# Gate projections moved into the seven-product block scheme, with branch operand preparation interleaved into the scheduled step loop

A Trainium2 kernel in Tile, reviewed for correctness before it was run.

## The reference

~~~python
import math
import jax, jax.numpy as jnp
from jax import lax
import numpy as np
D_MODEL = 1024
BATCH = 1
SEQ = 1024
DEPTH = 1
N_META = 16
BLOCK = 128
META_PAD = BLOCK - N_META
RET_HEADS = 4
RET_DK = D_MODEL // 8
RET_DV = D_MODEL // 4
DIFF_HEADS = 8
DIFF_HD = D_MODEL // 16
DIFF_VD = 2 * DIFF_HD
CONV_WIDTH = D_MODEL
CONV_K = 3
N_BRANCH = 3
BRANCH_W = D_MODEL
D_FF = 4 * D_MODEL
EPS = 1e-6
NEG_INF = -1e30
IN_WIDTHS = (RET_HEADS * RET_DK, RET_HEADS * RET_DK, RET_HEADS * RET_DV, RET_HEADS * RET_DV,
             2 * DIFF_HEADS * DIFF_HD, 2 * DIFF_HEADS * DIFF_HD, DIFF_HEADS * DIFF_VD,
             CONV_WIDTH, CONV_WIDTH, CONV_WIDTH, N_BRANCH * D_MODEL)
D_IN = sum(IN_WIDTHS)
kernel_name = "hybrid_retention_diffattn_shortconv_block"
def rms_norm(x, w):
    xf = x.astype(jnp.float32)
    y = xf * lax.rsqrt(jnp.mean(xf * xf, axis=-1, keepdims=True) + EPS)
    return (y * w.astype(jnp.float32)).astype(x.dtype)
def head_layer_norm(y):
    yf = y.astype(jnp.float32)
    mu = jnp.mean(yf, axis=-1, keepdims=True)
    var = jnp.mean(jnp.square(yf - mu), axis=-1, keepdims=True)
    return ((yf - mu) * lax.rsqrt(var + EPS)).astype(y.dtype)
def pad_front(t, n):
    return jnp.pad(t, [(0, 0), (n, 0)] + [(0, 0)] * (t.ndim - 2))
def column_bounds():
    bounds, start = [], 0
    for w in IN_WIDTHS:
        bounds.append((start, start + w))
        start += w
    return bounds
def retention(q, k, v):
    b = q.shape[0]
    dt = q.dtype
    k = k * (RET_DK ** -0.5)
    q, k, v = (pad_front(t, META_PAD) for t in (q, k, v))
    nc = q.shape[1] // BLOCK
    def chunks(t):
        return t.reshape(b, nc, BLOCK, RET_HEADS, t.shape[-1]).transpose(1, 0, 3, 2, 4)
    log_g = jnp.log1p(-jnp.exp2(-5.0 - jnp.arange(RET_HEADS, dtype=jnp.float32)))
    i = jnp.arange(BLOCK, dtype=jnp.float32)
    dist = i[:, None] - i[None, :]
    intra = jnp.where(dist >= 0, jnp.exp(log_g[:, None, None] * jnp.maximum(dist, 0.0)), 0.0).astype(dt)
    q_decay = jnp.exp(log_g[:, None] * (i + 1.0)).astype(dt)
    k_decay = jnp.exp(log_g[:, None] * (BLOCK - 1.0 - i)).astype(dt)
    s_decay = jnp.exp(log_g * BLOCK).astype(dt)
    def step(state, qkv):
        qc, kc, vc = qkv
        scores = jnp.einsum('bhid,bhjd->bhij', qc, kc) * intra
        out = (jnp.einsum('bhij,bhjv->bhiv', scores, vc)
               + jnp.einsum('bhid,bhdv->bhiv', qc * q_decay[:, :, None], state))
        state = state * s_decay[:, None, None] + jnp.einsum('bhjd,bhjv->bhdv', kc * k_decay[:, :, None], vc)
        return state, out
    s0 = jnp.zeros((b, RET_HEADS, RET_DK, RET_DV), dt)
    _, out = lax.scan(step, s0, (chunks(q), chunks(k), chunks(v)))
    out = out.transpose(1, 0, 3, 2, 4).reshape(b, nc * BLOCK, RET_HEADS, RET_DV)
    return out[:, META_PAD:]
def diff_attention(q, k, v, lam, subln_w, lam_init):
    b = q.shape[0]
    q, k, v = (pad_front(t, META_PAD) for t in (q, k, v))
    p = q.shape[1]
    nb = p // BLOCK
    kt = k.transpose(0, 2, 3, 1, 4)
    vt = v.transpose(0, 2, 1, 3)
    qb = q.reshape(b, nb, BLOCK, DIFF_HEADS, 2, DIFF_HD).transpose(1, 0, 3, 4, 2, 5)
    slopes = jnp.exp2(-8.0 / DIFF_HEADS * (jnp.arange(DIFF_HEADS, dtype=jnp.float32) + 1.0))
    kpos = jnp.arange(p)
    scale = DIFF_HD ** -0.5
    def block(args):
        qblk, bi = args
        qpos = bi * BLOCK + jnp.arange(BLOCK)
        dist = (qpos[:, None] - kpos[None, :]).astype(jnp.float32)
        valid = (dist >= 0) & (kpos[None, :] >= META_PAD)
        logits = (jnp.einsum('bhmqd,bhmkd->bhmqk', qblk, kt, preferred_element_type=jnp.float32) * scale
                  - slopes[:, None, None, None] * dist)
        probs = jax.nn.softmax(jnp.where(valid, logits, NEG_INF), axis=-1)
        attn = probs[:, :, 0] - lam * probs[:, :, 1]
        return jnp.einsum('bhqk,bhkv->bhqv', attn.astype(vt.dtype), vt)
    out = lax.map(block, (qb, jnp.arange(nb)))
    out = out.transpose(1, 0, 3, 2, 4).reshape(b, p, DIFF_HEADS, DIFF_VD)[:, META_PAD:]
    return rms_norm(out, subln_w) * (1.0 - lam_init)
def short_conv(u, w):
    return lax.conv_general_dilated(
        u, w[:, None, :].astype(u.dtype), window_strides=(1,), padding=[(CONV_K - 1, 0)],
        dimension_numbers=('NWC', 'WIO', 'NWC'), feature_group_count=u.shape[-1])
def hybrid_layer(x, layer, norm1_w, w_in, conv_w, lam_vecs, subln_w, w_branch, w_out, norm2_w, w_up, w_down):
    b, l, _ = x.shape
    h = rms_norm(x, norm1_w)
    (rq, rk, rv, rg, dq, dk, dv, cb, cc, cx, gates) = [h @ w_in[:, s:e] for s, e in column_bounds()]
    ret = retention(rq.reshape(b, l, RET_HEADS, RET_DK), rk.reshape(b, l, RET_HEADS, RET_DK),
                    rv.reshape(b, l, RET_HEADS, RET_DV))
    ret = head_layer_norm(ret).reshape(b, l, BRANCH_W) * jax.nn.silu(rg)
    lam_init = 0.8 - 0.6 * math.exp(-0.3 * layer)
    lv = lam_vecs.astype(jnp.float32)
    lam = jnp.exp(jnp.sum(lv[0] * lv[1])) - jnp.exp(jnp.sum(lv[2] * lv[3])) + lam_init
    diff = diff_attention(dq.reshape(b, l, DIFF_HEADS, 2, DIFF_HD), dk.reshape(b, l, DIFF_HEADS, 2, DIFF_HD),
                          dv.reshape(b, l, DIFF_HEADS, DIFF_VD), lam, subln_w, lam_init).reshape(b, l, BRANCH_W)
    conv = cb * short_conv(cc * cx, conv_w)
    g = jax.nn.sigmoid(gates.astype(jnp.float32)).astype(x.dtype).reshape(b, l, N_BRANCH, D_MODEL)
    merged = (g[:, :, 0] * (ret @ w_branch[0]) + g[:, :, 1] * (diff @ w_branch[1])
              + g[:, :, 2] * (conv @ w_branch[2]))
    x = x + merged @ w_out
    u = jnp.square(jax.nn.relu(rms_norm(x, norm2_w) @ w_up))
    return x + u @ w_down
def setup_inputs(seed: int = 0) -> dict:
    key = jax.random.key(seed)
    ks = jax.random.split(key, 13)
    nrm = jax.random.normal
    f32 = jnp.float32
    return {
        "x": nrm(ks[0], (BATCH, SEQ, D_MODEL), f32),
        "meta_tokens": nrm(ks[1], (N_META, D_MODEL), f32),
        "norm1_w": 1.0 + 0.02 * nrm(ks[2], (DEPTH, D_MODEL), f32),
        "w_in": nrm(ks[3], (DEPTH, D_MODEL, D_IN), f32) * D_MODEL ** -0.5,
        "conv_w": nrm(ks[4], (DEPTH, CONV_K, CONV_WIDTH), f32) * CONV_K ** -0.5,
        "diff_lambda": 0.1 * nrm(ks[5], (DEPTH, 4, DIFF_HD), f32),
        "diff_subln_w": 1.0 + 0.02 * nrm(ks[6], (DEPTH, DIFF_VD), f32),
        "w_branch": nrm(ks[7], (DEPTH, N_BRANCH, BRANCH_W, D_MODEL), f32) * BRANCH_W ** -0.5,
        "w_out": nrm(ks[8], (DEPTH, D_MODEL, D_MODEL), f32) * D_MODEL ** -0.5,
        "norm2_w": 1.0 + 0.02 * nrm(ks[9], (DEPTH, D_MODEL), f32),
        "w_up": nrm(ks[10], (DEPTH, D_MODEL, D_FF), f32) * D_MODEL ** -0.5,
        "w_down": nrm(ks[11], (DEPTH, D_FF, D_MODEL), f32) * D_FF ** -0.5,
        "final_norm_w": 1.0 + 0.02 * nrm(ks[12], (D_MODEL,), f32),
    }
def reference(x, meta_tokens, norm1_w, w_in, conv_w, diff_lambda, diff_subln_w, w_branch, w_out,
              norm2_w, w_up, w_down, final_norm_w):
    b = x.shape[0]
    meta = jnp.broadcast_to(meta_tokens.astype(x.dtype)[None], (b, N_META, D_MODEL))
    h = jnp.concatenate([meta, x], axis=1)
    for layer in range(DEPTH):
        h = hybrid_layer(h, layer, norm1_w[layer], w_in[layer], conv_w[layer], diff_lambda[layer],
                         diff_subln_w[layer], w_branch[layer], w_out[layer], norm2_w[layer],
                         w_up[layer], w_down[layer])
    return rms_norm(h[:, N_META:], final_norm_w)
_drawn_inputs = setup_inputs
def setup_inputs(seed=0):
    import zlib
    import numpy as np
    out = dict(_drawn_inputs(seed))
    spreads = {}
    factors = {'diff_subln_w': 7.148, 'norm2_w': 3.545, 'final_norm_w': 2.875}
    for name, (base, spread) in spreads.items():
        noise = np.random.default_rng([zlib.crc32(name.encode()), seed]).standard_normal(out[name].shape)
        drawn = base * np.exp(spread * noise) if base else spread * noise
        out[name] = __import__('jax').numpy.asarray(drawn.astype(out[name].dtype))
    for name, factor in factors.items():
        out[name] = (out[name] * factor).astype(out[name].dtype)
    return out
~~~

## The kernel before

This version passed the check below.

Parts that the change does not touch are left out, as marked.

~~~python
import math
from contextlib import ExitStack, nullcontext
import numpy as np
import concourse.bacc as bacc
import concourse.bass as bass
import concourse.tile as tile
from concourse import mybir
from concourse._compat import with_exitstack
from concourse.bass_utils import run_bass_kernel_spmd
F32 = mybir.dt.float32
F32R = mybir.dt.float32r
I32 = mybir.dt.int32
AF = mybir.ActivationFunctionType
ALU = mybir.AluOpType
P = 128
D = 1024
SEQ = 1024
META = 16
T = SEQ + META
KT = D // P
FF = 4 * D
EPS = 1e-6
NEG = -1e30
LAM_INIT = 0.8 - 0.6 * math.exp(-0.3 * 0)
RH = 4
DH = 8
G_RQ, G_RK, G_RV, G_RG = 0, 4, 8, 16
G_DQ, G_DK, G_DV = 24, 32, 40
G_CB, G_CC, G_CX, G_GATE = 48, 56, 64, 72
CH_ALL = ((0, 348), (348, 346), (694, 346))
CH_TOK = ((META, 512), (META + 512, 512))
CH_CONV = ((META - 2, 342), (META + 340, 342), (META + 682, 342))
V_N1, V_N2, V_FN, V_CONV, V_SUB = 0, 8, 16, 24, 48
R_GK, R_KD, R_KM, R_S, R_S2 = 0, 4, 8, 12, 16
C_Z, C_ID, C_MASK, C_RT = 0, T, T + P, T + 2 * P
C_W = T + 2 * P + 20
SLOTS = {"H": 16, "A": 6, "Q": 4, "B": 4, "S": 2, "C": 8, "t2": 7, "R": 1}
PSB = {"mm": 3, "s": 2, "t": 2, "o": 1}
TCK = dict(schedule_with_timeline_sim=True)
TURNS = ("mm", "s", "t", "mm", "s", "t", "mm")
LOE = (0, 1)
SQP = (2,)
SQL = 0
VL = 2
HP = 0
LAG = 1
POOLF = ((1, 2, 3, 5, 6, 7), (1, 3, 5, 7), (1, 5))
TAIL = ((0, 512), (512, 256), (768, 256))
ATT_WAITS = (0, 0, 1, 1, 1, 2, 2, 2, 1, 1, 2, 2)
RET_WAITS = (2, 1, 2, 1, 2, 1, 2, 1, 2)
# ... lines 51 to 61 left out
def trunk_kernel(ctx: ExitStack, tc, x, w_in, w_branch, w_out, w_up, w_down, w_down2, w_down3, vecs, lam_in, consts, y):
    nc = tc.nc
    PSUM = bass.MemoryType.PSUM
    mixers, gates = ExitStack(), ExitStack()
    cp = ctx.enter_context(tc.tile_pool(name="cp", bufs=1, side="left"))
    sm = mixers.enter_context(tc.tile_pool(name="sm", bufs=6, side="left"))
    ap = mixers.enter_context(tc.tile_pool(name="ap", bufs=1, side="left"))
    sp = mixers.enter_context(tc.tile_pool(name="sp", bufs=1, side="left"))
    xp = gates.enter_context(tc.tile_pool(name="xp", bufs=1, side="right"))
    wp = gates.enter_context(tc.tile_pool(name="wp", bufs=3, side="right"))
    ps = gates.enter_context(tc.tile_pool(name="ps", bufs=1, space=PSUM))
    dp = ctx.enter_context(tc.tile_pool(name="dp", bufs=1, space=bass.MemoryType.DRAM))
    uid = [0]
    def slot(tag, shape, dt=F32):
        uid[0] += 1
        return (xp if tag in ("H", "R", "t2") else sp).tile(shape, dt, tag=tag, bufs=SLOTS[tag], name=f"{tag}{uid[0]}")
    def bank(tag):
        uid[0] += 1
        return ps.tile([P, 512], F32, tag=tag, bufs=PSB[tag], name=f"p{tag}{uid[0]}")
    def small(shape, tag, dt=F32, bufs=4):
        uid[0] += 1
        return sm.tile(shape, dt, tag=tag, bufs=bufs, name=f"{tag}{uid[0]}")
    def dram(shape):
        uid[0] += 1
        return dp.tile(shape, F32, tag=f"d{uid[0]}", name=f"d{uid[0]}")
# ... lines 87 to 90 left out
    cst = ap.tile([P, C_W], F32, name="cst")
    vec = cp.tile([P, 49], F32, name="vec")
    onesr = cp.tile([P, P], F32R, name="onesr")
    epst = cp.tile([P, 1], F32, name="epst")
    wsub = cp.tile([P, 1], F32, name="wsub")
    nlam = cp.tile([P, 1], F32, name="nlam")
    ma = [ap.tile([96, 256], F32R, name=f"ma{i}") for i in range(1)]
    vm = [ap.tile([96, P], F32R, name=f"vm{i}") for i in range(2)]
# ... lines 99 to 108 left out
    for t in ma + vm:
        v.memset(f32(t), 0.0)
    def split(src, hi, lo, eng=None):
        a.copy(out=hi, in_=src)
        (eng or v).tensor_tensor(out=lo, in0=src, in1=f32(hi), op=ALU.subtract)
    HW = D // 2
    last_load = [None]
    def weights(src, tag=None, lo_eng=nc.gpsimd):
        out = []
        with tc.high_priority():
            for z in range(2):
                uid[0] += 1
                raw = wp.tile([P, HW], F32, tag="raw", name=f"raw{uid[0]}")
                last_load[0] = nc.sync.dma_start(out=raw, in_=src[:, z * HW:(z + 1) * HW])
                if tag is None:
                    hi = wp.tile([P, HW], F32R, tag="whi", name=f"whi{uid[0]}")
                    lo = wp.tile([P, HW], F32R, tag="wlo", name=f"wlo{uid[0]}")
# ... lines 126 to 171 left out
    H = [(slot("H", [P, T], F32R), slot("H", [P, T], F32R)) for _ in range(KT)]
    R = slot("R", [P, T])
# ... lines 174 to 222 left out
    dT, cT, rT = (dram([P, KT, SEQ]) for _ in range(3))
    def meta_stack(dst, src, first, scale=None):
        n = src.shape[-1]
        hi_rows = (0, 64) if first else (0, 32)
# ... lines 227 to 244 left out
    def diff_dense(h, out):
# ... lines 246 to 292 left out
        out.append(((q0, q1), (kk0, kk1), vh, vl))
    def diff_attn(h, ops):
        q, kk, vh, vl = ops
        qs = [None]
# ... lines 297 to 420 left out
    def ret_dense(h, out):
# ... lines 422 to 433 left out
        vt = [[slot("C", [P, 4, 256], F32R) for _ in range(2)] for _ in range(2)]
        def turn(z, vf):
            tp = bank("t")
            nc.tensor.transpose(tp[0:META, 0:P], vf[:, 0:META], ident)
# ... lines 438 to 475 left out
    def mm3(out, l, r, start, stop):
        nc.tensor.matmul(out, lhsT=l[0], rhs=r[0], start=start, stop=False)
        nc.tensor.matmul(out, lhsT=l[0], rhs=r[1], start=False, stop=False)
        nc.tensor.matmul(out, lhsT=l[1], rhs=r[0], start=False, stop=stop)
    def ret_core(h, ops, yt):
        q32, k32, vt = ops
        qh = slot("Q", [P, SEQ], F32R)
# ... lines 483 to 516 left out
        yt += [slot("A", [P, SEQ]) for _ in range(2)]
        def turn(c, ysb):
            tp = bank("t")
            for z in range(2):
# ... lines 521 to 525 left out
        for c in range(8):
# ... lines 527 to 543 left out
            if c % 2 == 1:
# ... lines 545 to 553 left out
                it = small([P, 2, 1], "it", dt=I32)
                v.tensor_scalar(out=it, in0=av.bitcast(I32), scalar1=1, scalar2=None, op0=ALU.logical_shift_right)
                v.tensor_scalar(out=it, in0=it, scalar1=-1, scalar2=0x5f3759df, op0=ALU.mult, op1=ALU.add)
                rr = it.bitcast(F32)
                tt = small([P, 2, 1], "tt")
                for _ in range(4):
                    v.tensor_tensor(out=tt, in0=rr, in1=rr, op=ALU.mult)
                    v.scalar_tensor_tensor(out=tt, in0=tt, scalar=-0.5, in1=av, op0=ALU.mult, op1=ALU.mult)
                    v.scalar_tensor_tensor(out=rr, in0=tt, scalar=1.5, in1=rr, op0=ALU.add, op1=ALU.mult)
                v.tensor_scalar(out=rr, in0=rr, scalar1=rt(R_S, h), scalar2=None, op0=ALU.mult)
                for j in range(2):
                    v.tensor_scalar(out=ysb[:, j], in0=ysb[:, j], scalar1=mv[:, j, 0:1], scalar2=rr[:, j],
                                    op0=ALU.subtract, op1=ALU.mult)
                pend.append((c - 1, ysb))
            yield RET_WAITS[1 + c]
            if c % 2 == 0 and pend:
                turn(*pend.pop(0))
        turn(*pend.pop(0))
    def chain(*gens):
        for g in gens:
            yield from g
    def weave(core, fill):
        for n in core:
            for _ in range(n):
                next(fill, None)
        for _ in fill:
            pass
# ... lines 581 to 584 left out
    for h in range(DH):
        ops = box.pop(0)
        nxt = diff_dense(h + 1, box) if h + 1 < DH else ret_dense(0, box)
        weave(diff_attn(h, ops), chain(nxt, conv(h)))
    prev = None
    for h in range(RH):
        for t in late:
            t()
        late.clear()
        ops = box.pop(0)
        yt = []
        fill = []
        if prev is not None:
            fill.append(ret_gate(h - 1, prev))
        if h + 1 < RH:
            fill.append(ret_dense(h + 1, box))
        weave(ret_core(h, ops, yt), chain(*fill))
        prev = yt
    for _ in ret_gate(RH - 1, prev):
        pass
    mixers.close()
    reuse = dict(bufs=1, reuse_waits="tile")
    pa = ctx.enter_context(tc.tile_pool(name="pa", side="left", **reuse))
    mp = ctx.enter_context(tc.tile_pool(name="mp", side="left", **reuse))
    RING = {"raw": 10, "w": 5, "t": 6, "g": 3, "k": 2, "X": 16}
    def half(i):
        return slice(i * 512, (i + 1) * 512)
    def temp(tag, shape, dt=F32):
        uid[0] += 1
        return (mp if tag in ("raw", "w") else mq).tile(shape, dt, tag=tag, bufs=RING[tag], name=f"{tag}{uid[0]}")
    def opnd(first, shape):
        uid[0] += 1
        pool, n = (pa, 8) if first else (pb, 6)
        return pool.tile(shape, F32R, tag="op", bufs=n, name=f"op{uid[0]}")
    ORDER = ("B11", "B21", "T1", "B22", "T2", "T3", "T4")
    PLAIN = {"B11": (0, 0), "B21": (1, 0), "B22": (1, 1)}
    BR = ((2, cT), (1, dT), (0, rT))
    GD = {br: dram([P, KT, SEQ]) for br, _ in BR}
    READY = ORDER[:5]
    TD = {br: {n: dram([P, 2, 4, 512] if n in READY else [P, 4, 512]) for n in ORDER} for br, _ in BR}
    def ready(br, k, n, src):
        w = temp("w", [P, 2, 512], F32R)
        split(src, w[:, 0], w[:, 1])
        nc.gpsimd.dma_start(out=TD[br][n][:, :, k], in_=f32(w))
    def branch_sums(br, k):
        src = dict(BR)[br]
        b = {}
        for z in range(2):
            for j in range(2):
                b[z, j] = temp("raw", [P, 512])
                nc.sync.dma_start(out=b[z, j], in_=src[:, 4 * z + k, half(j)])
        for n, zj in PLAIN.items():
            ready(br, k, n, b[zj])
        t1 = temp("raw", [P, 512])
        v.tensor_tensor(out=t1, in0=b[0, 1], in1=b[0, 0], op=ALU.subtract)
        t3, t2, t4 = b[1, 1], b[0, 0], b[1, 0]
        v.tensor_tensor(out=t3, in0=t3, in1=b[0, 1], op=ALU.subtract)
        v.tensor_tensor(out=t2, in0=t2, in1=t3, op=ALU.add)
        v.tensor_tensor(out=t4, in0=t4, in1=t2, op=ALU.subtract)
        for n, t in (("T3", t3), ("T4", t4)):
            nc.gpsimd.dma_start(out=TD[br][n][:, k], in_=t)
        ready(br, k, "T1", t1)
        ready(br, k, "T2", t2)
    turns[:] = TURNS
    last_sig = None
    SET = {}
    sums_todo = [(br, k) for br, _ in BR for k in range(4)]
    for n, (br, f) in enumerate((br, f) for br, _ in BR for f in range(KT)):
        wt = weights(w_in[G_GATE + br * KT + f], lo_eng=v)
        for c0, w in CH_TOK:
            pt = gemm(wt, H, c0, w)
            gt = slot("t2", [P, 512])
            scaled(gt, pt, c0, w)
            last_sig = a.activation(out=gt, in_=gt, func=AF.Sigmoid)
            nc.gpsimd.dma_start(out=GD[br][:, f, c0 - META:c0 - META + w], in_=gt)
        with tc.issue_after(getattr(last_load[0], "ins", last_load[0])):
            if n % 2 == 1:
                branch_sums(*sums_todo.pop(0))
            if 10 <= n < 18 and n % 2 == 0:
                name = ORDER[(n - 10) // 2]
                SET[name] = [opnd(True, [P, 4, 512]) for _ in range(2)]
                for z in range(2):
                    nc.sync.dma_start(out=f32(SET[name][z]), in_=TD[2][name][:, z])
    gates.close()
    pb = ctx.enter_context(tc.tile_pool(name="pb", side="right", **reuse))
    mq = ctx.enter_context(tc.tile_pool(name="mq", side="right", **reuse))
    p8 = ctx.enter_context(tc.tile_pool(name="p8", space=PSUM, **reuse))
    def acc_bank():
        uid[0] += 1
        return p8.tile([P, 512], F32, tag="b", bufs=8, name=f"pb{uid[0]}")
    LP, LL = 2, 3
    steps = []
    work = {}
    fetch = {}
    soon = {}
    def at(table, s, fn):
        table.setdefault(s, []).append(fn)
    class Quad:
        def __init__(self, srcs, nk, B, use, pre=False):
            self.srcs, self.nk, self.B, self.use, self.pre = srcs, nk, B, use, pre
            self.A = [[None, None] for _ in range(7)]
            self.raw = {}
            self.kept = {}
        def fill(self, i):
            for p in range(2):
                t = temp("raw", [P, 512])[:, 0:self.nk * P]
                nc.sync.dma_start(out=t, in_=self.srcs[p][i])
                self.raw[p, i] = t
        def load(self, i):
            if i < 2:
                self.fill(i)
# ... lines 696 to 698 left out
        def op(self, i, p, src):
            w = temp("w", [P, 2, 512], F32R)[:, :, 0:self.nk * P]
            split(src, w[:, 0], w[:, 1])
            self.A[i][p] = (w[:, 0], w[:, 1])
        def prep(self, i, half):
            r = self.raw
            comb = lambda d, x0, x1, o: v.tensor_tensor(out=d, in0=x0, in1=x1, op=o)
            for p in range(2) if half == 0 else ():
                if i == 2:
                    s1 = r[p, 4] = temp("raw", [P, 512])[:, 0:self.nk * P]
                    comb(s1, r[p, 2], r[p, 3], ALU.add)
                elif i == 3:
                    comb(r[p, 4], r[p, 4], r[p, 0], ALU.subtract)
                    comb(r[p, 1], r[p, 1], r[p, 4], ALU.subtract)
                elif i == 5:
                    comb(r[p, 0], r[p, 0], r[p, 2], ALU.subtract)
            self.op(i, half, r[half, (0, 1, 4, 1, 4, 0, 3)[i]])
        def pe(self, i, p):
            if i == 0:
# ... lines 718 to 721 left out
            more = i >= 3
            w, b, nk = self.A[i][p], self.B[ORDER[i]], self.nk
            for k in range(nk):
                s = slice(k * P, (k + 1) * P)
                first = k == 0 and not more
                nc.tensor.matmul(pt, lhsT=w[0][:, s], rhs=b[0][:, k], start=first, stop=False, skip_group_check=True)
                nc.tensor.matmul(pt, lhsT=w[0][:, s], rhs=b[1][:, k], start=False, stop=False, skip_group_check=True)
                nc.tensor.matmul(pt, lhsT=w[1][:, s], rhs=b[0][:, k], start=False, stop=k == nk - 1, skip_group_check=True)
        def keep(self, pt):
            t = temp("t", [P, 512])
            a.copy(out=t, in_=pt)
            return t
        def copy(self, i, p):
            K = self.kept
# ... lines 736 to 739 left out
            elif i == 5:
                self.add(K["ch", p], K["p5", p])
        def add(self, pt, sb):
            v.tensor_tensor(out=sb, in0=pt, in1=sb, op=ALU.add)
        def evac(self, i, p):
            K = self.kept
            if i == 0:
                K["p1", p] = self.keep(K["ch", p])
            elif i == 1:
                self.add(K["pt", p], K["p1", p])
                self.use(p, 0, 0, K["p1", p])
            elif i == 4:
                self.add(K["pt", p], K["u2", p])
                self.use(p, 0, 1, K["u2", p])
            elif i == 5:
                self.use(p, 1, 1, K["p5", p])
            elif i == 6:
                self.use(p, 1, 0, K["ch", p])
    def open_op(B, name, nk, left):
        if nk == 4:
            B[name] = (opnd(left, [P, 4, 512]), opnd(left, [P, 4, 512]))
        else:
            both = opnd(left, [P, 2, 2, 512])
            B[name] = (both[:, 0], both[:, 1])
    G = nc.gpsimd
    def turn_over(L, B, nk, source, in_parts, left_names):
        def load(name, z):
            if z == 0:
                open_op(B, name, nk, name in left_names)
            G.dma_start(out=f32(B[name][z]), in_=source(name)[:, z])
        whole = []
        for i, name in enumerate(ORDER):
            if name in in_parts:
                for z in range(2):
                    at(fetch, L + i + 1 + z, lambda name=name, z=z: load(name, z))
            else:
                at(fetch, L + i + 1, lambda name=name: whole_load(name))
                whole += [(name, k) for k in range(nk)]
        def whole_load(name):
            open_op(B, name, nk, name in left_names)
            G.dma_start(out=f32(B[name][1]), in_=source(name))
        def split_op(name, k):
            oh, ol = B[name]
            split(f32(ol[:, k]), oh[:, k], ol[:, k])
        n0 = 8 - len(whole) // nk
        turns = [8, 8, 10, 10, 10, 10, 11, 11] if len(whole) == 8 else [n0 + 2 + n // 3 for n in range(len(whole))]
        for n, (name, k) in zip(turns, whole):
            at(work, L + n, lambda name=name, k=k: split_op(name, k))
    def product_step(q, i):
        steps.append((lambda: q.load(i), lambda p: q.prep(i, p), lambda p: q.pe(i, p), lambda p: q.evac(i, p), lambda p: q.copy(i, p)))
    def pairs_of(w, quad):
        return [[w[2 * p + r][:, half(z)] for r in range(2) for z in range(2)] for p in (2 * quad, 2 * quad + 1)]
    M = {}
    FIRST = ORDER[:4]
    SETS = {2: SET, 1: {}, 0: {}}
    for n, (br, _) in enumerate(BR):
        for quad in range(2):
            L = len(steps)
            gt = {}
            def gate_load(r, j, br=br, quad=quad, gt=gt):
                for p in range(2):
                    gt[p, r, j] = temp("g", [P, 512])
                    nc.sync.dma_start(out=gt[p, r, j], in_=GD[br][:, 4 * quad + 2 * p + r, half(j)])
            def use(p, r, j, src, br=br, quad=quad, gt=gt):
                f = 4 * quad + 2 * p + r
                g = gt[p, r, j]
                if br == 2:
                    M[f, j] = temp("X", [P, 512])
                    v.tensor_tensor(out=M[f, j], in0=src, in1=g, op=ALU.mult)
                else:
                    v.tensor_tensor(out=g, in0=src, in1=g, op=ALU.mult)
                    v.tensor_tensor(out=M[f, j], in0=M[f, j], in1=g, op=ALU.add)
            for s, (r, j) in ((-1, (0, 0)), (2, (0, 1)), (4, (1, 1)), (5, (1, 0))):
                at(fetch, L + s, lambda r=r, j=j, fn=gate_load: fn(r, j))
            q = Quad(pairs_of(w_branch[br * KT:(br + 1) * KT], quad), 4, SETS[br], use)
            for i in range(7):
                product_step(q, i)
        if n < 2:
            nxt = BR[n + 1][0]
            turn_over(L, SETS[nxt], 4, lambda name, nxt=nxt: TD[nxt][name], READY, FIRST)
    def last_load(name):
        open_op(SET, name, 4, False)
        if name in READY:
            for z in range(2):
                G.dma_start(out=f32(SET[name][z]), in_=TD[2][name][:, z])
        else:
            G.dma_start(out=f32(SET[name][1]), in_=TD[2][name])
    def last_split(name):
        oh, ol = SET[name]
        for k in range(4):
            split(f32(ol[:, k]), oh[:, k], ol[:, k])
    for i, name in enumerate(ORDER[4:]):
        at(fetch, i, lambda name=name: last_load(name))
        if name not in READY:
            at(work, 2 + i, lambda name=name: last_split(name))
    MO = {}
    KO = (0, 1, 2, 3, 4, 6, 5, 7)
    def merged(f, js):
        if f not in MO:
            MO[f] = opnd(True, [P, 2, SEQ])
        for j in js:
            split(M[f, j], MO[f][:, 0, half(j)], MO[f][:, 1, half(j)])
    for s, todo in ((3, ((0, (0, 1)), (1, (0, 1)))), (4, ((2, (0, 1)), (3, (0, 1)))), (5, ((4, (0,)), (6, (0,)))),
                    (8, ((4, (1,)), (6, (1,)))), (9, ((5, (1,)), (7, (1,))))):
        for f, js in todo:
            at(work, L + s, lambda f=f, js=js: merged(f, js))
    at(soon, L + 7, lambda: [merged(f, (0,)) for f in (5, 7)])
    S0 = len(steps)
    X2 = {}
    xd = dram([P, KT, SEQ])
    xin, sq, acc, R2 = {}, {}, {}, {}
    class Out:
        def __init__(self, j, f):
            self.j, self.f = j, f
            self.w = []
        def load(self):
            self.raw = [temp("raw", [P, 512]) for _ in range(2)]
            for z in range(2):
                nc.sync.dma_start(out=self.raw[z], in_=w_out[self.f][:, half(z)])
        def load_x(self):
            self.x = temp("g", [P, 512])
            nc.sync.dma_start(out=self.x, in_=x[:, self.f, META + self.j * 512:META + self.j * 512 + 512])
        def prep(self, z):
            w = temp("w", [P, 2, 512], F32R)
            split(self.raw[z], w[:, 0], w[:, 1])
            self.w.append(w)
        def pe(self, p):
            if p == 0:
                self.pt = acc_bank()
            for n in range(4 * p, 4 * p + 4):
                k = KO[n]
                wt, s = self.w[k // 4], slice(k % 4 * P, k % 4 * P + P)
                mh, ml = MO[k][:, 0, half(self.j)], MO[k][:, 1, half(self.j)]
                nc.tensor.matmul(self.pt, lhsT=wt[:, 0, s], rhs=mh, start=n == 0, stop=False)
                nc.tensor.matmul(self.pt, lhsT=wt[:, 0, s], rhs=ml, start=False, stop=False)
                nc.tensor.matmul(self.pt, lhsT=wt[:, 1, s], rhs=mh, start=False, stop=n == 7)
        def evac(self, p):
            if p == 0:
                return
            f, j = self.f, self.j
            xc = X2[f, j] = temp("X", [P, 512])
            v.tensor_tensor(out=xc, in0=self.pt, in1=self.x, op=ALU.add)
            if f == 0:
                acc[j] = temp("k", [P, 512])
                a.activation(out=acc[j], in_=xc, func=AF.Square)
            else:
                sq[j] = temp("t", [P, 512])
                a.activation(out=sq[j], in_=xc, func=AF.Square)
                if f < KT - 1:
                    v.tensor_tensor(out=acc[j], in0=acc[j], in1=sq[j], op=ALU.add)
        def store(self):
            G.dma_start(out=xd[:, self.f, half(self.j)], in_=X2[self.f, self.j])
    for j in range(2):
        for f in range(KT):
            o = Out(j, f)
            s = len(steps)
            at(fetch, s - 2, o.load_x)
            at(fetch, s + 1, o.store)
            steps.append((o.load, o.prep, o.pe, o.evac, lambda p: None))
    def token_scale(j):
        ssq = acc_bank()
        nc.tensor.matmul(ssq, lhsT=ones, rhs=acc[j], start=True, stop=False)
        nc.tensor.matmul(ssq, lhsT=ones, rhs=sq[j], start=False, stop=True)
        R2[j] = rstd_from(ssq, D, temp("k", [P, 512]), temp("t", [P, 512]))
    US = {}
    U_LEFT = ORDER[3:]
    def blk(z, j, k):
        return X2[4 * z + k, j]
    def normalise(z, j, k):
        xc = blk(z, j, k)
        f = 4 * z + k
        v.scalar_tensor_tensor(out=xc, in0=xc, scalar=vec[:, V_N2 + f:V_N2 + f + 1], in1=R2[j], op0=ALU.mult, op1=ALU.mult)
    def up_ops(name, src, ks):
        if name not in US:
            open_op(US, name, 4, name in U_LEFT)
        for k in ks:
            split(blk(*src, k), US[name][0][:, k], US[name][1][:, k])
    def up_plain(name, ks):
        for k in ks:
            normalise(*PLAIN[name], k)
        up_ops(name, PLAIN[name], ks)
    def differ(dst, x0, x1, ks=range(4)):
        for k in ks:
            v.tensor_tensor(out=blk(*dst, k), in0=blk(*x0, k), in1=blk(*x1, k), op=ALU.subtract)
    def up_t1(ks):
        for k in ks:
            normalise(0, 1, k)
        differ((0, 1), (0, 1), (0, 0), ks)
        up_ops("T1", (0, 1), ks)
    E0 = len(steps)
    mid = {S0 + 9: lambda: token_scale(0), E0: lambda: token_scale(1)}
    for n, name in enumerate(ORDER[:2]):
        for z in range(2):
            at(work, S0 + 10 + 2 * n + z, lambda name=name, z=z: up_plain(name, (2 * z, 2 * z + 1)))
    def up_norm(name):
        for k in range(4):
            normalise(*PLAIN[name], k)
    for n, fn in ((1, lambda: up_t1((0, 1))), (2, lambda: up_t1((2, 3))), (3, lambda: up_norm("B22")),
                  (4, lambda: up_ops("B22", (1, 1), range(4))), (5, lambda: differ((1, 1), (1, 1), (0, 1))),
                  (6, lambda: up_ops("T2", (1, 1), range(4))), (6, lambda: differ((0, 0), (1, 1), (0, 0))),
                  (7, lambda: up_ops("T3", (0, 0), range(4))), (7, lambda: differ((1, 0), (1, 0), (1, 1))),
                  (8, lambda: up_ops("T4", (1, 0), range(4)))):
        at(work, E0 + n, fn)
    BLOCKS = ((0, 4), (4, 4), (8, 4), (12, 2))
    U_READY = ("B11", "B21")
    U_PARTS = [U_READY if n == 4 else ORDER for _, n in BLOCKS]
    UD = [{name: dram([P, 2, n, 512] if name in U_PARTS[b] else [P, n, 512]) for name in ORDER} for b, (_, n) in enumerate(BLOCKS)]
    UL = [dram([P, 2, SEQ]) for _ in range(4)]
    FIRST_U = ["g", "g", "g", "k"]
    now = [0]
    spare = [0]
    def pick_h():
        spare[0] += 1
        return "gggkk"[spare[0] % 5]
    def up_use(pair):
        U = {}
        def put(dst, src):
            at(fetch, now[0] + 1, lambda: G.dma_start(out=dst, in_=src))
        b = min(pair // 4, 3)
        def in_parts(u, dst):
            h = temp(pick_h() if pair >= 12 else "X", [P, 512])
            split(u, h.bitcast(F32R), u.bitcast(F32R))
            put(dst(0), h)
            put(dst(1), u)
        def store(name, u):
            if name in U_PARTS[b]:
                in_parts(u, lambda z: UD[b][name][:, z, pair - 4 * b])
            else:
                put(UD[b][name][:, pair - 4 * b], u)
        def use(p, r, j, src):
            if pair in (4, 5) and (r, j) == (0, 0):
                u = src
            else:
                u = temp(FIRST_U[pair] if pair < 4 and (r, j) == (0, 0) else "X", [P, 512])
            U[r, j] = u
            a.activation(out=u, in_=src, func=AF.Relu)
            a.activation(out=u, in_=u, func=AF.Square)
            if pair >= 14:
                at(work, now[0] + 1, lambda: in_parts(u, lambda z: UL[2 * (pair - 14) + r][:, z, half(j)]))
                return
            if (r, j) == (1, 1) and "B22" not in U_PARTS[b]:
                store("B22", u)
            if (r, j) == (1, 0):
                at(work, now[0] + 3 + (2 if pair in (10, 11) else 3) * p, sums)
        def sums():
            t3, t2, t4 = (temp("X", [P, 512]) for _ in range(3))
            v.tensor_tensor(out=t3, in0=U[1, 1], in1=U[0, 1], op=ALU.subtract)
            v.tensor_tensor(out=t2, in0=t3, in1=U[0, 0], op=ALU.add)
            v.tensor_tensor(out=U[0, 1], in0=U[0, 1], in1=U[0, 0], op=ALU.subtract)
            v.tensor_tensor(out=t4, in0=U[1, 0], in1=t2, op=ALU.subtract)
            done = (("T1", U[0, 1]), ("T3", t3), ("T2", t2), ("T4", t4), ("B11", U[0, 0]), ("B21", U[1, 0]))
            if "B22" in U_PARTS[b]:
                rest = done[4:] + (("B22", U[1, 1]),)
                at(work, now[0] + 1, lambda: [store(name, t) for name, t in rest])
                done = done[:4]
            for name, t in done:
                store(name, t)
        return use
    ups = []
    for q in range(8):
        uses = [up_use(p) for p in (2 * q, 2 * q + 1)]
        ups.append(Quad(pairs_of(w_up, q), 4, US, lambda p, r, j, src, uses=uses: uses[p](p, r, j, src), pre=q < 3))
    for q, i in [(q, i) for q in range(3) for i in range(2)] + [(q, i) for q in range(3) for i in range(2, 7)] + \
            [(q, i) for q in (6, 3, 4, 5, 7) for i in range(7)]:
        product_step(ups[q], i)
    DS = [{} for _ in BLOCKS]
    D0 = len(steps)
    XR = {}
    def load_res(p, r, j):
        XR[2 * p + r, j] = temp("X", [P, 512])
        nc.sync.dma_start(out=XR[2 * p + r, j], in_=xd[:, 2 * p + r, half(j)])
    for quad in range(2):
        for s, (r, j) in ((0, (0, 0)), (2, (0, 1)), (3, (1, 1)), (4, (1, 0))):
            for p in range(2):
                at(fetch, D0 + 7 * quad + s, lambda p=2 * quad + p, r=r, j=j: load_res(p, r, j))
    def down_use(p, r, j, src):
        xc = XR[2 * p + r, j]
        v.tensor_tensor(out=xc, in0=src, in1=xc, op=ALU.add)
    for b, (p0, nk) in enumerate(BLOCKS):
        turn_over(len(steps) - 7, DS[b], nk, lambda name, b=b: UD[b][name], U_PARTS[b], U_LEFT)
        for quad in range(2):
            srcs = []
            for fp in (2 * quad, 2 * quad + 1):
                w = w_down[4 * b + fp] if nk == 4 else w_down2[fp]
                srcs.append([w[:, (2 * r + z) * nk * P:(2 * r + z + 1) * nk * P] for r in range(2) for z in range(2)])
            q = Quad(srcs, nk, DS[b], lambda p, r, j, src, quad=quad: down_use(2 * quad + p, r, j, src))
            for i in range(7):
                product_step(q, i)
    us, wts = [], []
    def last_u(j):
        both = opnd(True, [P, 2, SEQ])
        G.dma_start(out=f32(both), in_=UL[j])
        us.append((both[:, 0], both[:, 1]))
    def last_w(fp):
        w = opnd(False, [P, 2, 2, HW])
        pair = []
        for z in range(2):
            raw = temp("raw", [P, HW])
            nc.sync.dma_start(out=raw, in_=w_down3[fp][:, z * HW:(z + 1) * HW])
            split(raw, w[:, z, 0], w[:, z, 1])
            pair.append((w[:, z, 0], w[:, z, 1]))
        wts.append(pair)
    N = len(steps)
    for j in range(4):
        at(fetch, N - 12 + j, lambda j=j: last_u(j))
        at(work, (N - 8 + 2 * j) if j < 3 else N, lambda j=j: last_w(j))
    with tc.issue_after(getattr(last_sig, "ins", last_sig)):
        a.preload_act_table_set("natural_log_exp_and_others")
    with tc.manual_schedule():
        for s in range(-LL, N + 2):
            now[0] = s
            if 0 < s <= N:
                steps[s - 1][4](1)
                steps[s - 1][3](0)
                steps[s - 1][3](1)
            for fn in soon.get(s, ()):
                fn()
            if 0 <= s < N:
                steps[s][2](0)
                if s in mid:
                    mid[s]()
                steps[s][2](1)
            if 0 <= s + LP < N:
                steps[s + LP][1](0)
            if 0 <= s < N:
                steps[s][4](0)
            if 0 <= s + LP < N:
                steps[s + LP][1](1)
            for fn in work.get(s, ()):
                fn()
            if 0 <= s + LL < N:
                steps[s + LL][0]()
            for fn in fetch.get(s, ()):
                fn()
    def last_down(c0, w):
        acc = None
        j, c = c0 // 512, slice(c0 % 512, c0 % 512 + w)
        for f in range(KT):
            pt = acc_bank()[:, 0:w]
            for i in range(4):
                kstep(pt, [wts[f // 2][f % 2]], us, i, c0, w, i == 0, i == 3)
            xc = XR[f, j][:, c]
            v.tensor_tensor(out=xc, in0=pt, in1=xc, op=ALU.add)
            sq = temp("t", [P, w])
            a.activation(out=sq, in_=xc, func=AF.Square)
            if f == 0:
                acc = sq
            elif f < KT - 1:
                (nc.gpsimd if w == 512 else v).tensor_tensor(out=acc, in0=acc, in1=sq, op=ALU.add)
            a.activation(out=xc, in_=xc, func=AF.Copy, scale=vec[:, V_FN + f:V_FN + f + 1])
            yield
        ssq = acc_bank()[:, 0:w]
        nc.tensor.matmul(ssq, lhsT=ones, rhs=acc, start=True, stop=False)
        nc.tensor.matmul(ssq, lhsT=ones, rhs=sq, start=False, stop=True)
        r = rstd_from(ssq, D, temp("t", [P, w]), temp("t", [P, w]))
        n = 2
        for k2 in range(KT // n):
            ot = f32(opnd(False, [P, n, w]))
            for k in range(n):
                eng = nc.gpsimd if (n * k2 + k) % 8 in POOLF[TAIL.index((c0, w))] else v
                eng.tensor_tensor(out=ot[:, k], in0=XR[n * k2 + k, j][:, c], in1=r, op=ALU.mult)
            nc.sync.dma_start(out=y[:, n * k2:n * k2 + n, c0:c0 + w], in_=ot)
            yield
    pieces = [last_down(c0, w) for c0, w in TAIL]
    for _ in range(KT):
        next(pieces[0])
    for done, cur in zip(pieces, pieces[1:]):
        for f in range(KT):
            next(cur)
            if f >= LAG:
                next(done, None)
        for _ in done:
            pass
    for _ in pieces[-1]:
        pass
def shape_consts():
    i = np.arange(P, dtype=np.float64)[:, None]
    j = np.arange(T, dtype=np.float64)[None, :]
    dist = META + 7 * P + i - j
    z = np.where(dist >= 0, -dist, NEG)
# ... lines 1120 to 1135 left out
def kernel(x, meta_tokens, norm1_w, w_in, conv_w, diff_lambda, diff_subln_w, w_branch, w_out,
# ... lines 1137 to 1162 left out
    aps = [nc.dram_tensor(k, t.shape, F32, kind="ExternalInput").ap() for k, t in arrays.items()]
    out = nc.dram_tensor("y", (P, KT, SEQ), F32, kind="ExternalOutput").ap()
# ... lines 1165 to 1170 left out
~~~

## The change

The change computes twenty of the twenty-four gate feature blocks with the seven-product `Quad` scheme already used for the branch, up and down projections, and leaves only the first four on the plain GEMM. The normalised input is rebuilt from `x`, `V_N1` and `R`. Four of its operands stay in SBUF as `HS`, and three pass through DRAM as `HD`. The sums that prepare the branch operands `TD` move out of the old gate loop into small work units, spread over turns 1 to 37 by the `ROOM` table. Branch 2's operands then arrive through the same `turn_over` as the other branches.

~~~diff
--- before.py
+++ after.py
@@ -621,51 +621,46 @@
     BR = ((2, cT), (1, dT), (0, rT))
     GD = {br: dram([P, KT, SEQ]) for br, _ in BR}
     READY = ORDER[:5]
     TD = {br: {n: dram([P, 2, 4, 512] if n in READY else [P, 4, 512]) for n in ORDER} for br, _ in BR}
-    def ready(br, k, n, src):
-        w = temp("w", [P, 2, 512], F32R)
-        split(src, w[:, 0], w[:, 1])
-        nc.gpsimd.dma_start(out=TD[br][n][:, :, k], in_=f32(w))
-    def branch_sums(br, k):
-        src = dict(BR)[br]
+    FIRST = ORDER[:4]
+    HS = {n: [opnd(True, [P, 4, 512]) for _ in range(2)] for n in FIRST}
+    HD = {n: dram([P, 2, 4, 512]) for n in ORDER[4:]}
+    def input_sums(k):
         b = {}
         for z in range(2):
             for j in range(2):
                 b[z, j] = temp("raw", [P, 512])
-                nc.sync.dma_start(out=b[z, j], in_=src[:, 4 * z + k, half(j)])
-        for n, zj in PLAIN.items():
-            ready(br, k, n, b[zj])
+                nc.sync.dma_start(out=b[z, j], in_=x[:, 4 * z + k, META + j * 512:META + j * 512 + 512])
+        for z in range(2):
+            for j in range(2):
+                f = 4 * z + k
+                v.scalar_tensor_tensor(out=b[z, j], in0=b[z, j], scalar=vec[:, V_N1 + f:V_N1 + f + 1],
+                                       in1=R[:, META + j * 512:META + j * 512 + 512], op0=ALU.mult, op1=ALU.mult)
         t1 = temp("raw", [P, 512])
         v.tensor_tensor(out=t1, in0=b[0, 1], in1=b[0, 0], op=ALU.subtract)
+        for n, t in (("B11", b[0, 0]), ("B21", b[1, 0]), ("T1", t1), ("B22", b[1, 1])):
+            split(t, HS[n][0][:, k], HS[n][1][:, k])
         t3, t2, t4 = b[1, 1], b[0, 0], b[1, 0]
         v.tensor_tensor(out=t3, in0=t3, in1=b[0, 1], op=ALU.subtract)
         v.tensor_tensor(out=t2, in0=t2, in1=t3, op=ALU.add)
         v.tensor_tensor(out=t4, in0=t4, in1=t2, op=ALU.subtract)
-        for n, t in (("T3", t3), ("T4", t4)):
-            nc.gpsimd.dma_start(out=TD[br][n][:, k], in_=t)
-        ready(br, k, "T1", t1)
-        ready(br, k, "T2", t2)
+        for n, t in (("T2", t2), ("T3", t3), ("T4", t4)):
+            w = temp("w", [P, 2, 512], F32R)
+            split(t, w[:, 0], w[:, 1])
+            nc.gpsimd.dma_start(out=HD[n][:, :, k], in_=f32(w))
     turns[:] = TURNS
-    last_sig = None
-    SET = {}
-    sums_todo = [(br, k) for br, _ in BR for k in range(4)]
-    for n, (br, f) in enumerate((br, f) for br, _ in BR for f in range(KT)):
-        wt = weights(w_in[G_GATE + br * KT + f], lo_eng=v)
+    for f in range(4):
+        wt = weights(w_in[G_GATE + 2 * KT + f], lo_eng=v)
         for c0, w in CH_TOK:
             pt = gemm(wt, H, c0, w)
             gt = slot("t2", [P, 512])
             scaled(gt, pt, c0, w)
-            last_sig = a.activation(out=gt, in_=gt, func=AF.Sigmoid)
-            nc.gpsimd.dma_start(out=GD[br][:, f, c0 - META:c0 - META + w], in_=gt)
+            a.activation(out=gt, in_=gt, func=AF.Sigmoid)
+            nc.gpsimd.dma_start(out=GD[2][:, f, c0 - META:c0 - META + w], in_=gt)
         with tc.issue_after(getattr(last_load[0], "ins", last_load[0])):
-            if n % 2 == 1:
-                branch_sums(*sums_todo.pop(0))
-            if 10 <= n < 18 and n % 2 == 0:
-                name = ORDER[(n - 10) // 2]
-                SET[name] = [opnd(True, [P, 4, 512]) for _ in range(2)]
-                for z in range(2):
-                    nc.sync.dma_start(out=f32(SET[name][z]), in_=TD[2][name][:, z])
+            for k in ((0, 1), (2,), (3,), ())[f]:
+                input_sums(k)
     gates.close()
     pb = ctx.enter_context(tc.tile_pool(name="pb", side="right", **reuse))
     mq = ctx.enter_context(tc.tile_pool(name="mq", side="right", **reuse))
     p8 = ctx.enter_context(tc.tile_pool(name="p8", space=PSUM, **reuse))
@@ -788,11 +783,78 @@
     def product_step(q, i):
         steps.append((lambda: q.load(i), lambda p: q.prep(i, p), lambda p: q.pe(i, p), lambda p: q.evac(i, p), lambda p: q.copy(i, p)))
     def pairs_of(w, quad):
         return [[w[2 * p + r][:, half(z)] for r in range(2) for z in range(2)] for p in (2 * quad, 2 * quad + 1)]
+    def gate_use(br, quad):
+        def use(p, r, j, src):
+            f = 4 * quad + 2 * p + r
+            g = temp("X", [P, 512]) if (r, j) == (1, 0) else src
+            a.activation(out=g, in_=src, func=AF.Sigmoid)
+            at(fetch, now[0] + 1, lambda: G.dma_start(out=GD[br][:, f, half(j)], in_=g))
+        return use
+    now = [0]
+    spare = [0]
+    def pick_h():
+        spare[0] += 1
+        return "gggkk"[spare[0] % 5]
+    def input_load(name):
+        open_op(HS, name, 4, False)
+        for z in range(2):
+            G.dma_start(out=f32(HS[name][z]), in_=HD[name][:, z])
+    for i, name in enumerate(ORDER[4:]):
+        at(fetch, i, lambda name=name: input_load(name))
+    for br, quad in ((2, 1), (1, 0), (1, 1), (0, 0), (0, 1)):
+        q = Quad(pairs_of(w_in[G_GATE + br * KT:G_GATE + (br + 1) * KT], quad), 4, HS, gate_use(br, quad))
+        for i in range(7):
+            product_step(q, i)
+    at(work, len(steps) + 1, lambda: a.preload_act_table_set("natural_log_exp_and_others"))
+    def branch_unit(br, k):
+        b, t = {}, {}
+        def load():
+            for z in range(2):
+                for j in range(2):
+                    b[z, j] = temp("X", [P, 512])
+                    nc.sync.dma_start(out=b[z, j], in_=dict(BR)[br][:, 4 * z + k, half(j)])
+        def put(dst, src):
+            at(fetch, now[0], lambda: G.dma_start(out=dst, in_=src))
+        def parts(n, src):
+            u = src()
+            h = temp(pick_h(), [P, 512])
+            split(u, h.bitcast(F32R), u.bitcast(F32R))
+            put(TD[br][n][:, 0, k], h)
+            put(TD[br][n][:, 1, k], u)
+        def comb(n, x0, x1, op, out=None):
+            x0, x1 = x0(), x1()
+            t[n] = out() if out else temp("X", [P, 512])
+            v.tensor_tensor(out=t[n], in0=x0, in1=x1, op=op)
+            if n in ("T3", "T4"):
+                put(TD[br][n][:, k], t[n])
+        B = lambda z, j: lambda: b[z, j]
+        W = lambda n: lambda: t[n]
+        return load, [lambda: comb("T3", B(1, 1), B(0, 1), ALU.subtract),
+                      lambda: parts("B22", B(1, 1)),
+                      lambda: comb("T1", B(0, 1), B(0, 0), ALU.subtract, B(0, 1)),
+                      lambda: comb("T2", W("T3"), B(0, 0), ALU.add),
+                      lambda: parts("B11", B(0, 0)),
+                      lambda: parts("T1", W("T1")),
+                      lambda: comb("T4", B(1, 0), W("T2"), ALU.subtract),
+                      lambda: parts("B21", B(1, 0)),
+                      lambda: parts("T2", W("T2"))]
+    ROOM = (3, 1, 3, 3, 5, 2, 4)
+    turn, room = 1, ROOM[1]
+    for br, _ in BR:
+        for k in range(4):
+            load, ops = branch_unit(br, k)
+            at(fetch, turn - 2, load)
+            for fn in ops:
+                while room == 0:
+                    turn += 1
+                    room = ROOM[turn % 7]
+                at(work, turn, fn)
+                room -= 1
     M = {}
-    FIRST = ORDER[:4]
-    SETS = {2: SET, 1: {}, 0: {}}
+    SETS = {br: {} for br, _ in BR}
+    turn_over(len(steps) - 7, SETS[2], 4, lambda name: TD[2][name], READY, FIRST)
     for n, (br, _) in enumerate(BR):
         for quad in range(2):
             L = len(steps)
             gt = {}
@@ -816,23 +878,8 @@
                 product_step(q, i)
         if n < 2:
             nxt = BR[n + 1][0]
             turn_over(L, SETS[nxt], 4, lambda name, nxt=nxt: TD[nxt][name], READY, FIRST)
-    def last_load(name):
-        open_op(SET, name, 4, False)
-        if name in READY:
-            for z in range(2):
-                G.dma_start(out=f32(SET[name][z]), in_=TD[2][name][:, z])
-        else:
-            G.dma_start(out=f32(SET[name][1]), in_=TD[2][name])
-    def last_split(name):
-        oh, ol = SET[name]
-        for k in range(4):
-            split(f32(ol[:, k]), oh[:, k], ol[:, k])
-    for i, name in enumerate(ORDER[4:]):
-        at(fetch, i, lambda name=name: last_load(name))
-        if name not in READY:
-            at(work, 2 + i, lambda name=name: last_split(name))
     MO = {}
     KO = (0, 1, 2, 3, 4, 6, 5, 7)
     def merged(f, js):
         if f not in MO:
@@ -945,13 +992,8 @@
     U_PARTS = [U_READY if n == 4 else ORDER for _, n in BLOCKS]
     UD = [{name: dram([P, 2, n, 512] if name in U_PARTS[b] else [P, n, 512]) for name in ORDER} for b, (_, n) in enumerate(BLOCKS)]
     UL = [dram([P, 2, SEQ]) for _ in range(4)]
     FIRST_U = ["g", "g", "g", "k"]
-    now = [0]
-    spare = [0]
-    def pick_h():
-        spare[0] += 1
-        return "gggkk"[spare[0] % 5]
     def up_use(pair):
         U = {}
         def put(dst, src):
             at(fetch, now[0] + 1, lambda: G.dma_start(out=dst, in_=src))
@@ -1042,10 +1084,8 @@
     N = len(steps)
     for j in range(4):
         at(fetch, N - 12 + j, lambda j=j: last_u(j))
         at(work, (N - 8 + 2 * j) if j < 3 else N, lambda j=j: last_w(j))
-    with tc.issue_after(getattr(last_sig, "ins", last_sig)):
-        a.preload_act_table_set("natural_log_exp_and_others")
     with tc.manual_schedule():
         for s in range(-LL, N + 2):
             now[0] = s
             if 0 < s <= N:
~~~

## The check

The check is the build for the chip, then a run in the instruction-level simulator with its race detector on. The run must end, and the outputs must be finite and agree with the reference within bounds. The ways it can end:

A. it passes
B. a data race: two accesses to the same memory (SBUF, PSUM or DRAM) that nothing orders, a PSUM bank conflict among them
C. a semaphore race: a wait that different increments can meet, or an increment or clear that is not ordered with a wait and can change what the wait sees
D. deadlock or hang: instructions wait on each other for ever, whether the build finds the cycle, the simulator stops, or the run times out
E. NaN or inf turns up in an output or on the way
F. wrong values: finite, but they differ from the reference by more than the check allows
G. a read of memory that was never written or still holds another tile's data, or an access out of bounds
H. the build refuses the kernel: no space, an operand or instruction that the hardware rules do not allow, or a check of the builder such as low-precision accumulation
I. the chip stops the program with an error

## The review, before the run

**Input operands.** `input_sums` splits B11, B21, T1 and B22 before it overwrites `b[1, 1]`, `b[0, 0]` and `b[1, 0]` with T3, T2 and T4. The signs match the removed `branch_sums`. `HS` takes 4 × 2 = 8 tiles of `pa`, which has exactly 8. T2, T3 and T4 take the 6 slots of `pb`. They load at fetch 0, 1 and 2 and are first used at steps 4, 5 and 6. `HD[n][:, :, k]` is `[P, 2, 512]`, as is `w`. `R` is read before `gates.close()`.

**Gate outputs.** `f = 4 * quad + 2 * p + r` agrees with `pairs_of`. Features 0–3 of branch 2 come from the plain loop, and the five quads cover the other twenty. For (1,0) the source is the PSUM chain, so an `X` tile is used and DMA never touches PSUM. The other three are SBUF copies with no later reader. Ring `t`, for a quad starting at L:
- p1 ×2 live from L+1 to fetch L+3.
- p5 ×2 live from L+2 or L+3 to fetch L+7.
- u2 ×2 live from L+4 or L+5 to fetch L+6.

At most 4 of the 6 slots are live.

**Branch units.** There are 12 × 9 = 108 operations. `ROOM` sums to 21 per seven turns, starting at turn 1. Operation 36 falls on turn 13, operation 72 on turn 25, operation 102 on turn 34 and operation 108 on turn 37. `TD[2]` is read from fetch 29, `TD[1]` from 43 and `TD[0]` from 57, all after their writes. Within a unit every plain value is consumed before `parts` replaces it with its low part. T3 precedes B22, T1 and T2 precede B11, and T4 precedes B21 and T2's split. `put` files its DMA in `fetch` for the current turn during work, and `fetch.get(s, ())` runs afterwards, so nothing is lost.

**Ring X (16).** A unit needs four loads plus T3, T2 and T4. The worst overlaps, at fetches 4, 16 and 25, hold about 11, and a quad's last outputs add 2. The sixteen `M` tiles start at iteration 37, when the units are ending.

**Rings g (3) and k (2): the place that deserves the least trust.** Each unit makes five picks: g, g, k, k, g. At work 34, T2 of unit 11 and B22 of unit 12 both hold a `g`. `gate_load` for L = 35 is registered earlier at fetch 34 and asks for two more before the puts that free the first two. That is four requests for three slots in code order.

The loads are on the sync queue and the freeing puts on gpsimd. Ahead of those puts on gpsimd are the T2 and T3 operand loads, whose `pb` slots step 32 and step 33 have released, and two gate stores. None of them waits for the blocked load, so there is no cycle.

The old code already did this: `gate_load` at L+4 wants two while the (0,1) pair lives until L+5, and it passed. At work 35 B11 takes the third slot. At 37 one `g` plus two loads make three. `k` never exceeds two in a turn.

**Operand turnover.** `turn_over(28)` reloads B11 at 29 after step 28, and so on to B22 at 32 after step 31. T2 follows at 33 after step 32. This is the spacing of the existing branch turnovers.

**Activation tables.** The last Sigmoid is evacuated at iteration 35 and the preload is at work 36. The Trainium skill's "ScalarE: Activation LUTs" says cheap functions such as copy are in every set. The splits before and after are therefore safe.

**PSUM.** Bank use per quad is unchanged. The `ch` bank is read at L+7 before the next quad's first matmul.

**Names.** `now`, `spare`, `pick_h` and `FIRST` are only moved. Sixty extra picks leave the five-cycle in phase. The closures bind per call.

**Numerics.** The products keep the three-pass split used elsewhere, on an input of order one. The remaining doubt is the omitted code, where `H` should be `x` times `V_N1` with `R` applied at the output.

Chances: A 0.87, B 0.02, C 0.01, D 0.04, E 0.01, F 0.02, G 0.01, H 0.02, I 0.00.
Forecast: A

## The result

The version passed the check. It also gave the right result on a Trainium2 chip.

## Why

The build found no deadlock over slots, the race detector stayed quiet, and the values matched. The code shows why at each risky place.

**The `g` ring.** It has 3 slots. By the `ROOM` count, work 34 runs operations 99 to 102. Operation 99 splits T2 of the eleventh unit and operation 101 splits B22 of the twelfth, and both picks give `g`.

In code order the two holders are written first, in work 34. The `gate_load` for step 35 follows in fetch 34 and asks for two more. The DMAs that free the holders come last in the same fetch. So one gate load waits for a release that stands later in the code.

That is safe because the waiter is on the sync queue (`nc.sync.dma_start(out=gt[p, r, j], ...)`) and the freeing stores are on gpsimd (`G.dma_start(out=dst, in_=src)`), and because nothing those stores wait for, the splits of work 34 and the gpsimd transfers ahead of them, needs the blocked load. The old code also requested a slot before its release in code order: the (1,1) pair is requested at L+4 while the (0,1) pair is held until L+5, where a VectorE read frees it. Had the freeing stores stood behind that load on the sync queue, each would wait for the other (not run).

**In-place order inside a unit.** `parts` overwrites its source with the low half, and T1 overwrites `b[0, 1]`. The list keeps every plain read ahead:
- T3 comes before B22 and T1.
- T1 and T2 come before B11.
- T4 comes before B21 and before the split of T2.

Swapping T1 ahead of T3 would make T3 read the difference instead of `b[0, 1]`, giving finite wrong values (not run).

**DRAM hand-offs.** The last operation for branch 2 is number 36, on turn 13, and `turn_over(len(steps) - 7, ...)` first reads at fetch 29. Branch 1 ends on turn 25 and is read from 43. Branch 0 ends on turn 37 and is read from 57. `put` files under `now[0]` during work, and `fetch.get(s, ())` follows in the same iteration. Filing under an iteration already past would drop the store, with no error from the loop itself (not run).

**Operand slots.** `HS` fills the 8 tiles of `pa` and, with T2 to T4, the 6 of `pb`. B11 of branch 2 is opened at fetch 29, after step 28 made the last read of the old B11; each later name follows at the same distance.

**Gate outputs.** Three of the four quadrants apply Sigmoid in place on a `t` tile. The three pairs named in the visible lines are six tiles, which equals the ring, so a quad fits whatever the moment each pair opens, if the left-out lines of `Quad.copy` open no others. The fourth source is the PSUM chain, and `temp("X", [P, 512]) if (r, j) == (1, 0) else src` keeps the DMA off PSUM. Its read comes before the next step's matmuls in the same iteration.

**Activation set.** The last Sigmoid runs in iteration 35, and the preload is filed at `len(steps) + 1`, which is 36.

**Numerics.** The input is rebuilt as `x` times `V_N1` times `R`, and the products keep three passes.

What stays open: some lines of `Quad.copy`, and the code that makes `H` and `R`, are left out. That nothing reads `u2` or `p5` after the in-place Sigmoid, and that the rebuilt input equals what `H` stood for, is shown only by the matching output. No run shows how often the `g` ring actually waits.

## On a chip

The simulator pass alone left open whether the chip stays within bounds on the twenty gate blocks that now come from the seven-product scheme; the chip run gave the right result. That ScalarE evaluates a fitted table to an error budget rests on the Trainium skill's page "ScalarE: Activation LUTs". Nothing shown says how many chip runs were made, so a rare timing effect is not excluded.

## The review in hindsight

The forecast was right. The step that decided it was the `g` ring: "The loads are on the sync queue and the freeing puts on gpsimd." The review placed the holders, the waiting load and the freeing stores in code order, counted four requests for three slots, and found the same pattern in the version that had passed.

Two steps were weaker than they read. "At most 4 of the 6 slots are live" and "SBUF copies with no later reader" both lean on lines of `Quad.copy` that are left out. For the first, the visible lines support only a looser bound: the three named pairs of a quad make six tiles, the size of the ring, if the left-out lines open no others. The second had only partial support in the visible lines, where p1 already had an in-place precedent in `up_use` but u2 and p5 did not.

The `raw` and `w` rings inside `input_sums` were not counted at all. They draw 5 and 3 tiles per `k` from rings of 10 and 5.

## What to carry to other kernels

When preparation work is moved into a hand-ordered step loop, turn the spreading table into real turn numbers and compare each DRAM write with its first read. For every ring shared with the old work, list holders, waiters and freeing instructions in code order. Where the order is fixed by `tc.manual_schedule()`, as in this step loop, and a waiter stands before the instruction that frees its slot, check that the two are on different queues and that nothing ahead of the freeing one on its queue, and nothing it depends on, waits for the waiter, directly or through other instructions. Check in-place splits and sums for any plain read that comes after the overwrite.
